# A change to a kernel

A Trainium2 kernel in Tile for eight cores. Each change is traced through the code before it is run; then its result is given, and at the end why.

## The inputs

From the reference program:

~~~python
D_MODEL = 1024
BATCH = 1
SEQ = 1024
DEPTH = 1
GRID_W = 64
N_META = 16
EPS = 1e-6
NA_HEADS = 8
NA_HEAD_DIM = 64
NA_WIDTH = NA_HEADS * NA_HEAD_DIM
NA_WIN_H = 8
NA_WIN_W = 16
HG_HEADS = 4
HG_DK = 128
HG_DV = 128
HG_KDIM = HG_HEADS * HG_DK
HG_VDIM = HG_HEADS * HG_DV
HG_CHUNK = 16
D_FF = 4 * D_MODEL
IN_SPLIT = (NA_WIDTH, NA_WIDTH, NA_WIDTH,
            HG_KDIM, HG_KDIM, HG_KDIM, HG_VDIM, HG_VDIM,
            D_MODEL, D_MODEL)
IN_COLS = sum(IN_SPLIT)
kernel_name = "hybrid_natten_hgrn2_griffin_block"
_drawn_inputs = setup_float32
def setup_float32(seed: int = 0) -> dict:
    key = jax.random.key(0)
    ks = jax.random.split(key, 14)
    f32 = jnp.float32
    nrm = lambda k, shape, s: jax.random.normal(k, shape, f32) * s
    return {
        "x": nrm(ks[0], (BATCH, SEQ, D_MODEL), 1.0),
        "meta_tokens": nrm(ks[1], (N_META, D_MODEL), 1.0),
        "w_in": nrm(ks[2], (DEPTH, D_MODEL, IN_COLS), D_MODEL ** -0.5),
        "w_na_out": nrm(ks[3], (DEPTH, NA_WIDTH, D_MODEL), NA_WIDTH ** -0.5),
        "w_hg_out": nrm(ks[4], (DEPTH, HG_VDIM, D_MODEL), HG_VDIM ** -0.5),
        "w_o": nrm(ks[5], (DEPTH, D_MODEL, D_MODEL), D_MODEL ** -0.5),
        "w_up": nrm(ks[6], (DEPTH, D_MODEL, D_FF), D_MODEL ** -0.5),
        "w_down": nrm(ks[7], (DEPTH, D_FF, D_MODEL), D_FF ** -0.5),
        "norm_mix": 1.0 + nrm(ks[8], (DEPTH, D_MODEL), 0.05),
        "norm_mlp": 1.0 + nrm(ks[9], (DEPTH, D_MODEL), 0.05),
        "norm_final": 1.0 + nrm(ks[10], (D_MODEL,), 0.05),
        "hg_norm": 1.0 + nrm(ks[11], (DEPTH, HG_VDIM), 0.05),
        "na_rpb": nrm(ks[12], (DEPTH, NA_HEADS, 2 * NA_WIN_H - 1, 2 * NA_WIN_W - 1), 0.1),
        "hg_lb_logits": nrm(ks[13], (2, DEPTH + 1, HG_KDIM), 0.5),
    }
def setup_float32(seed=0):
    import zlib
    import numpy as np
    out = dict(_drawn_inputs(seed))
    spreads = {}
    factors = {'hg_norm': 3.246, 'na_rpb': 8.0, 'hg_lb_logits': 3.418}
    for name, (base, spread) in spreads.items():
        noise = np.random.default_rng([zlib.crc32(name.encode()), seed]).standard_normal(out[name].shape)
        drawn = base * np.exp(spread * noise) if base else spread * noise
        out[name] = __import__('jax').numpy.asarray(drawn.astype(out[name].dtype))
    for name, factor in factors.items():
        out[name] = (out[name] * factor).astype(out[name].dtype)
    return out
def setup_inputs():
    return {k: jnp.asarray(v).astype(jnp.bfloat16) for k, v in setup_float32(0).items()}
~~~

## The kernel

This version passes the check below.

~~~python
import numpy as np
import ml_dtypes
import concourse.bass as bass
from concourse import mybir
from concourse.replica_groups import PhysicalAddress, get_dma_mask_from_physical, logical_to_physical_core_id
AF = mybir.ActivationFunctionType
OP = mybir.AluOpType
AX = mybir.AxisListType
BF = mybir.dt.bfloat16
F32 = mybir.dt.float32
U16 = mybir.dt.uint16
GROUPS = [list(range(8))]
EPS = 1e-6
NEG = -1e30
NSLAB = 11
KT_RANGE = [(0, 4), (0, 4), (0, 5), (1, 6), (2, 7), (3, 8), (4, 8), (4, 8)]
def input_shard_spec():
    return {}
def _tables():
    b = ml_dtypes.bfloat16
    eye = np.eye(128, dtype=np.float32)
    w = np.arange(64)[None, :, None]
    c = np.arange(64)[None, None, :]
    d = np.arange(31)[:, None, None]
    g = (w - c + 15 == d).astype(np.float32).reshape(31, 4096)
    jr = np.zeros((15, 17), np.float32)
    for j in range(15):
        jr[j, 1 + j] = 1
    small = np.zeros((2, 128, 78), np.float32)
    for a in range(2):
        for cc in range(64):
            st = min(max(cc - 8, 0), 48)
            for ww in range(64):
                if not (st <= ww < st + 16):
                    small[:, a * 64 + cc, ww] = NEG
        for j in range(10):
            if not (-4 <= (j - 4) - a <= 3):
                small[:, a * 64:(a + 1) * 64, 64 + j] = NEG
    p = np.arange(128)
    msk = np.zeros((2, 128, 6, 32), np.uint16)
    s = np.arange(128)[:, None] % 32
    t = np.arange(32)[None, :]
    for dr in range(2):
        small[dr, :, 74] = 1 - dr
        small[dr, :, 75] = (p // 32) % 2 == dr
        small[dr, :, 76] = (p // 64) % 2 == dr
        msk[dr, :, 0] = (s == t)
        for i, h in enumerate((1, 2, 4, 8, 16)):
            es, et = (s // h) % 2, (t // h) % 2
            msk[dr, :, 1 + i] = (s // (2 * h) == t // (2 * h)) & (es == dr) & (et == 1 - dr)
    return eye.astype(b), g.astype(b), jr.astype(b), small.astype(b), msk
def kernel(tc, ins, outs):
    nc = tc.nc
    out = outs[0]
    perm_np, g_np, jr_np, small_np, msk_np = _tables()
    permd = nc.inline_tensor(perm_np, name="c_perm")
    gd = nc.inline_tensor(g_np, name="c_g")
    jrd = nc.inline_tensor(jr_np, name="c_jr")
    smalld = nc.inline_tensor(small_np, name="c_small")
    mskd = nc.inline_tensor(msk_np, name="c_msk")
    pid = nc.partition_id()
    dirv = pid % 2
    hd = pid // 2
    x = ins["x"][0]
    w_in = ins["w_in"][0]
    wv = w_in.rearrange("(k p) f -> p k f", p=128)
    from contextlib import ExitStack
    with ExitStack() as es:
        es.enter_context(tc.manual_schedule())
        P1 = es.enter_context(tc.sbuf_pool(name="p1", bufs=1))
        slabs = es.enter_context(tc.sbuf_pool(name="slabs", bufs=NSLAB))
        ps = es.enter_context(tc.psum_pool(name="ps", bufs=2))
        PA = es.enter_context(tc.sbuf_pool(name="pa", bufs=1))
        early = ExitStack()
        P2 = early.enter_context(tc.sbuf_pool(name="p2", bufs=1))
        wk = early.enter_context(tc.sbuf_pool(name="wk", bufs=2))
        sm = P1
        def psum(shape, dt, tag, bufs):
            return ps.tile(shape, dt, tag=tag, name="ps_" + tag, bufs=bufs)
        def mm_t():
            return psum([128, 512], F32, "mm", 2)
        nhalf = P1.tile([128, 8], F32, name="nhalf")
        nc.gpsimd.memset(nhalf[:], -0.5)
        perm = P1.tile([128, 128], BF, name="perm")
        xo = P1.tile([128, 1024], BF, name="xo")
        nc.sync.dma_start(out=xo[:], in_=x[bass.ds(pid * 128, 128), :])
        wg = [None] * 5
        wgv = [wv[:, :, 3584 + 512 * j: 4096 + 512 * j] for j in range(5)]
        wg[0] = slabs.tile([128, 8, 512], BF, tag="slab", name="slab", bufs=NSLAB)
        nc.scalar.dma_start(out=wg[0][:, 0:2], in_=wgv[0][:, 0:2])
        aT = PA.tile([128, 8, 8, 128], BF, name="aT", tag="aT")
        aTd = aT[:].rearrange("p r k t -> p r (k t)")
        gather = ExitStack()
        cc = gather.enter_context(tc.collective(replica_groups=GROUPS, shared_outs=[aTd], sems=1))
        nc.sync.dma_start(out=perm[:], in_=permd[:, :])
        I_ = perm[:]
        dumm = P1.tile([128, 512], BF, name="dumm")
        nc.vector.memset(dumm[:], 0.0)
        warm = P1.tile([128, 1], F32, name="warm")
        nc.scalar.activation(warm[:], nhalf[:, 0:1], AF.Tanh)
        gl = P1.tile([18, 128], BF, name="gl")
        nc.scalar.dma_start(out=gl[0:8, :], in_=ins["norm_mix"][0].rearrange("(k p) -> k p", p=128))
        nc.scalar.dma_start(out=gl[8:16, :], in_=ins["norm_mlp"][0].rearrange("(k p) -> k p", p=128))
        nc.scalar.dma_start(
            out=gl[16:18, :], in_=ins["hg_lb_logits"][bass.ds(dirv, 1), :, bass.ds(hd * 128, 128)].rearrange("o l p -> (o l) p"))
        wp = mm_t()
        for i in range(8):
            nc.tensor.matmul(wp[:], lhsT=dumm[:, 0:128], rhs=dumm[:], start=True, stop=True)
        wz = P2.tile([128, 8, 128], BF, name="wz")
        wq = P2.tile([128, 8, 128], BF, name="wq")
        wvi = P2.tile([128, 8, 192], BF, name="wvi")
        wqk = P2.tile([128, 8, 128], BF, name="wqk")
        jr = P2.tile([15, 17], BF, name="jr")
        nc.sync.dma_start(out=jr[:], in_=jrd[:, :])
        G = P2.tile([31, 64, 64], BF, name="G", tag="G")
        rpb = P2.tile([15, 31], BF, name="rpb")
        nc.sync.dma_start(out=rpb[:], in_=ins["na_rpb"][0][bass.ds(pid, 1), :, :].rearrange("o p f -> p (o f)"))
        nc.sync.dma_start(out=G[:], in_=gd[:, :].rearrange("p (w c) -> p w c", c=64))
        nc.sync.dma_start(out=wg[0][:, 2:8], in_=wgv[0][:, 2:8])
        nc.sync.dma_start(out=wz[:], in_=wv[:, :, bass.ds(2048 + dirv * 512 + hd * 128, 128)])
        small = P1.tile([128, 78], BF, name="small")
        nc.sync.dma_start(out=small[:], in_=smalld[bass.ds(dirv, 1), :, :].rearrange("o p f -> p (o f)"))
        msk = P2.tile([128, 6, 32], U16, name="msk")
        nc.sync.dma_start(out=msk[:], in_=mskd[bass.ds(dirv, 1), :, :, :].rearrange("o p a b -> p (o a) b"))
        xm = P2.tile([16, 1024], BF, name="xm")
        nc.sync.dma_start(out=xm[:], in_=ins["meta_tokens"][:, :])
        def slab(src, shape):
            t = slabs.tile(shape, BF, tag="slab", name="slab", bufs=NSLAB)
            nc.sync.dma_start(out=t[:], in_=src)
            return t
        def wg_slab(j):
            wg[j] = slab(wgv[j], [128, 8, 512])
        D = P2.tile([128, 8, 32], BF, name="D")
        nc.gpsimd.memset(D[:], 0.0)
        VI = P2.tile([128, 8, 193], BF, name="VI")
        nc.gpsimd.memset(VI[:, :, 192:193], 1.0)
        VIm = P2.tile([128, 193], BF, name="VIm")
        nc.gpsimd.memset(VIm[:], 0.0)
        nc.gpsimd.memset(VIm[:16, 192:193], 1.0)
        qT = P2.tile([128, 1024], BF, name="qT")
        kT = P2.tile([128, 1040], BF, name="kT")
        nc.vector.memset(qT[64:128, :], 0.0)
        nc.vector.memset(kT[64:128, :], 0.0)
        pes = {nk: [P2.tile([128, nk * 128 + 128], BF, name="pe%d%d" % (nk, b)) for b in range(2)] for nk in (4, 5)}
        for nk in (4, 5):
            for t in pes[nk]:
                nc.gpsimd.memset(t[:, nk * 128:], 0.0)
        glT = P1.tile([128, 18], F32, name="glT")
        gmix, gmlp, lg = glT[:, 0:8], glT[:, 8:16], glT[:, 16:18]
        aTo = P2.tile([128, 8, 128], BF, name="aTo")
        aTm = P2.tile([128, 8, 16], BF, name="aTm")
        def rstd_of(ms, n, parts, name):
            v = P1.tile([128, 4], F32, tag="ms", name="ms", bufs=4)
            r = P1.tile([128, 4], F32, tag="rs", name="rs", bufs=6)
            nc.gpsimd.tensor_scalar(out=v[:parts, :n], in0=ms, scalar1=EPS, scalar2=None, op0=OP.add)
            nc.gpsimd.tensor_tensor(out=r[:parts, :n], in0=v[:parts, :n], in1=nhalf[:parts, :n], op=OP.pow)
            return r
        def mean_sq(dst, src, parts, on_act):
            junk = wk.tile([128, 1024], BF, tag="junk%d" % on_act, name="junk", bufs=1)
            if on_act:
                nc.scalar.activation(junk[:parts, :], src, AF.Square, scale=1.0 / 32, accum_out=dst)
            else:
                nc.vector.scalar_tensor_tensor(out=junk[:parts, :], in0=src, scalar=1.0 / 1024, in1=src,
                                               op0=OP.mult, op1=OP.mult, accum_out=dst)
        ssqx = P2.tile([128, 9], F32, name="ssqx")
        def own_tokens():
            junk = wk.tile([128, 1024], BF, tag="junk1", name="junk", bufs=1)
            nc.scalar.activation(junk[:, 0:512], xo[:, 0:512], AF.Square, scale=1.0 / 32, accum_out=ssqx[:, 0:1])
            nc.vector.scalar_tensor_tensor(out=junk[:, 512:1024], in0=xo[:, 512:1024], scalar=1.0 / 1024, in1=xo[:, 512:1024],
                                           op0=OP.mult, op1=OP.mult, accum_out=ssqx[:, 1:2])
            v = P1.tile([128, 4], F32, tag="ms", name="ms", bufs=4)
            r = P1.tile([128, 4], F32, tag="rs", name="rs", bufs=6)
            nc.gpsimd.tensor_scalar(out=v[:, 0:1], in0=ssqx[:, 0:1], scalar1=ssqx[:, 1:2], scalar2=EPS, op0=OP.add, op1=OP.add)
            nc.gpsimd.tensor_tensor(out=r[:, 0:1], in0=v[:, 0:1], in1=nhalf[:, 0:1], op=OP.pow)
            tp0 = psum([128, 18], BF, "tp", 1)
            nc.tensor.transpose(tp0[:], gl[:], perm[:18, :18])
            nc.vector.tensor_copy(glT[:], tp0[:])
            bias_rows()
            xs = P2.tile([128, 1024], BF, name="xs")
            for hh in range(2):
                sl = slice(hh * 512, hh * 512 + 512)
                nc.vector.tensor_scalar(out=xs[:, sl], in0=xo[:, sl], scalar1=r[:, 0:1], scalar2=None, op0=OP.mult)
            tps = []
            for hh in range(2):
                tp = psum([128, 4, 128], BF, ("tp", "hg")[hh], 1)
                for k in range(4):
                    nc.tensor.transpose(tp[:, k, :], xs[:, (4 * hh + k) * 128:(4 * hh + k + 1) * 128], I_)
                tps.append(tp)
            nc.vector.tensor_tensor(out=aTo[:, 0:4, :], in0=tps[0][:], in1=gmix[:, 0:4].unsqueeze(2).to_broadcast([128, 4, 128]), op=OP.mult)
            for k in (6, 7):
                nc.scalar.activation(aTo[:, k, :], tps[1][:, k - 4, :], AF.Copy, scale=gmix[:, k:k + 1])
            nc.vector.tensor_tensor(out=aTo[:, 4:6, :], in0=tps[1][:, 0:2, :], in1=gmix[:, 4:6].unsqueeze(2).to_broadcast([128, 2, 128]), op=OP.mult)
        def x_meta_stat():
            mean_sq(ssqx[:16, 8:9], xm[:], 16, True)
            r = rstd_of(ssqx[:16, 8:9], 1, 16, "m")
            nc.vector.tensor_scalar(out=xm[:], in0=xm[:], scalar1=r[:16, 0:1], scalar2=None, op0=OP.mult)
        def gather_tokens():
            (recv,) = cc.sems
            inc = cc.remote_dma_broadcast_einops(aTd, aTo[:].rearrange("p k t -> p (k t)"), remote_sem=recv, repeat="R p f -> S p R f")
            nc.gpsimd.memset(wq[:, 0, 0:1], 0.0)
            x_meta_stat()
            cc.wait_inc(recv, inc, acquire=[aTd])
            gather.close()
        def x_meta():
            p = psum([128, 8, 16], BF, "tp", 1)
            for k in range(8):
                nc.tensor.transpose(p[:, k, :], xm[:, k * 128:(k + 1) * 128], perm[:16, :16])
            nc.vector.tensor_tensor(out=aTm[:], in0=p[:], in1=gmix.unsqueeze(2).to_broadcast([128, 8, 16]), op=OP.mult)
        a_c = P2.tile([128, 1], F32, name="a_c")
        na_c = P2.tile([128, 1], F32, name="na_c")
        oma = P2.tile([128, 1], F32, name="oma")
        dl = P2.tile([128, 1], F32, name="dl")
        def gate_consts():
            nc.vector.tensor_tensor(out=dl[:], in0=lg[:, 0:1], in1=lg[:, 1:2], op=OP.subtract)
            nc.scalar.activation(dl[:], dl[:], AF.Tanh, scale=0.5)
            nc.vector.tensor_scalar(out=a_c[:], in0=dl[:], scalar1=-0.25, scalar2=0.25, op0=OP.mult, op1=OP.add)
            nc.vector.tensor_scalar(out=na_c[:], in0=a_c[:], scalar1=-1.0, scalar2=None, op0=OP.mult)
            nc.vector.tensor_scalar(out=oma[:], in0=a_c[:], scalar1=-1.0, scalar2=1.0, op0=OP.mult, op1=OP.add)
        f = P2.tile([128, 1040], F32, name="f")
        K = P2.tile([128, 1040], BF, name="K")
        q2 = P2.tile([128, 1024], BF, name="q2")
        Q = P2.tile([128, 1024], BF, name="Q")
        def proj(p, w, g):
            for k in range(8):
                nc.tensor.matmul(p[:], lhsT=w[:, k, :], rhs=aT[:, 4 * g:4 * g + 4, k, :], start=(k == 0), stop=(k == 7))
        def zfk(p, c0, n):
            sl = slice(c0, c0 + n)
            th = wk.tile([128, 512], F32, tag="th", name="th", bufs=3)
            nc.scalar.activation(th[:, :n], p[:, :n], AF.Tanh, scale=0.5)
            nc.vector.tensor_scalar(out=f[:, sl], in0=th[:, :n], scalar1=a_c[:], scalar2=oma[:], op0=OP.mult, op1=OP.add)
            nc.gpsimd.tensor_scalar(out=K[:, sl], in0=th[:, :n], scalar1=na_c[:], scalar2=a_c[:], op0=OP.mult, op1=OP.add)
        def qfin(p, g):
            sl = slice(g * 512, g * 512 + 512)
            tq = wk.tile([128, 512], F32, tag="th", name="tq", bufs=3)
            nc.scalar.activation(tq[:], p[:], AF.Tanh, scale=0.5)
            nc.vector.scalar_tensor_tensor(out=q2[:, sl], in0=tq[:], scalar=1.0, in1=p[:], op0=OP.add, op1=OP.mult)
            nc.vector.tensor_tensor(out=Q[:, sl], in0=q2[:, sl], in1=f[:, sl], op=OP.mult)
        FQ = []
        def fill(us):
            while us > 0 and FQ:
                try:
                    us -= next(FQ[0])
                except StopIteration:
                    FQ.pop(0)
        def half(gen, n):
            for _ in range(n):
                yield next(gen)
        def upto(n):
            while len(FQ) > n:
                fill(0.01)
        def values(j):
            p = mm_t()
            for tt in range(2):
                for k in range(8):
                    nc.tensor.matmul(p[:, tt * 192:(tt + 1) * 192], lhsT=aT[:, 2 * j + tt, k, :],
                                     rhs=wvi[:, k, :], start=(k == 0), stop=(k == 7))
                    if tt * k < 7:
                        yield 0.1
            nc.scalar.activation(VI[:, 2 * j:2 * j + 2, 0:192], p[:, 0:384].rearrange("p (a b) -> p a b", a=2), AF.Copy)
            yield 0.1
        def zqk_meta():
            p = mm_t()
            for k in range(8):
                nc.tensor.matmul(p[:, 0:16], lhsT=wz[:, k, :], rhs=aTm[:, k, :], start=(k == 0), stop=(k == 7))
            for k in range(8):
                nc.tensor.matmul(p[:, 16:32], lhsT=wqk[:, k, :], rhs=aTm[:, k, :], start=(k == 0), stop=(k == 7))
            zfk(p, 1024, 16)
            nc.scalar.activation(kT[0:64, 1024:1040], p[64:128, 16:32], AF.Copy)
            yield 0.45
        def values_meta():
            p = mm_t()
            for k in range(8):
                nc.tensor.matmul(p[:16, 0:192], lhsT=aTm[:, k, :], rhs=wvi[:, k, :], start=(k == 0), stop=(k == 7))
                if k < 7:
                    yield 0.1
            nc.scalar.activation(VIm[:16, 0:192], p[:16, 0:192], AF.Copy)
            yield 0.1
        def qk(c0, n):
            p = mm_t()
            for k in range(8):
                nc.tensor.matmul(p[:, :n], lhsT=wqk[:, k, :],
                                 rhs=aT[:, c0 // 128:c0 // 128 + 4, k, :], start=(k == 0), stop=(k == 7))
                if k < 7:
                    yield n / 2000
            nc.scalar.activation(qT[0:64, c0:c0 + n], p[0:64, :n], AF.Copy, scale=0.125)
            nc.scalar.activation(kT[0:64, c0:c0 + n], p[64:128, :n], AF.Copy)
            yield n / 2000
        R = P2.tile([31, 17], BF, name="R")
        def bias_rows():
            p = psum([128, 512], F32, "hg", 1)
            nc.tensor.matmul(p[:31, 0:17], lhsT=rpb[:], rhs=jr[:], start=True, stop=True)
            nc.vector.tensor_copy(R[:], p[:31, 0:17])
        def bias_tables():
            tb = psum([128, 64, 16], F32, "S", 2)
            for w_ in range(64):
                for a in range(2):
                    nc.tensor.matmul(tb[64 * a:64 * a + 64, w_, :], lhsT=G[:, w_, :], rhs=R[:, 1 - a:17 - a], start=True, stop=True,
                                     skip_group_check=True)
                if w_ < 63:
                    yield 0.055
            nc.vector.tensor_tensor(out=T2[:], in0=tb[:].rearrange("p w m -> p m w"),
                                    in1=small[:, 0:64].unsqueeze(1).to_broadcast([128, 16, 64]), op=OP.add)
            nc.vector.tensor_tensor(out=T2i[:], in0=T2[:, 3:13, :], in1=small[:, 64:74].unsqueeze(2).to_broadcast([128, 10, 64]), op=OP.add)
            yield 0.02
        T2 = P2.tile([128, 16, 64], BF, name="T2")
        T2i = P2.tile([128, 10, 64], BF, name="T2i")
        fl = P2.tile([128, 3], F32, name="fl")
        src = dirv
        dst = dirv * (-1) + 1
        Fs = [f] + [P2.tile([128, 1024 >> (l + 1)], F32, name="F%d" % (l + 1)) for l in range(7)]
        tag = ("hg", "tp")
        def tree_ps(g, l, n):
            t = psum([128, 512], F32, tag[g], 1)[:, 0:4 * n] if l % 2 else psum([128, 1024], F32, "S", 2)[:, 0:4 * n]
            return t.rearrange("p (a b) -> p a b", a=4)
        def small_level(g, rhs, mi):
            pl = tree_ps(g, mi, 32)
            for c in range(4):
                for j in range(4):
                    o = g * 512 + c * 128 + 32 * j
                    nc.tensor.matmul(pl[32 * j:32 * j + 32, c, :], lhsT=K[:, o:o + 32], rhs=rhs[:, o:o + 32],
                                     start=True, stop=True, skip_group_check=True)
            return lambda: nc.vector.copy_predicated(D[:, 4 * g:4 * g + 4, :], msk[:, mi, :].unsqueeze(1).to_broadcast([128, 4, 32]), pl[:])
        def level(g, l):
            if l < 0:
                return small_level(g, q2, 0)()
            h = 1 << l
            n = 512 >> l
            cs = slice(4 * g, 4 * g + 4)
            post = None
            if h <= 16:
                post = small_level(g, Q, 1 + l)
            elif h == 32:
                for j in range(4):
                    nc.vector.tensor_copy(A[32 * j:32 * j + 32, cs, 32 * j:32 * j + 32], D[32 * j:32 * j + 32, cs, :])
                pl = tree_ps(g, 6, 32)
                for c in range(4):
                    for j in range(4):
                        o = g * 512 + c * 128
                        nc.tensor.matmul(pl[32 * j:32 * j + 32, c, :], lhsT=K[:, o + 32 * j:o + 32 * j + 32],
                                         rhs=Q[:, o + 32 * (j ^ 1):o + 32 * (j ^ 1) + 32], start=True, stop=True, skip_group_check=True)
                for j in range(4):
                    nc.scalar.activation(A[32 * j:32 * j + 32, cs, 32 * (j ^ 1):32 * (j ^ 1) + 32], pl[32 * j:32 * j + 32, :, :], AF.Copy,
                                         scale=fl[32 * j:32 * j + 32, 1:2])
            else:
                pl = tree_ps(g, 7, 64)
                for c in range(4):
                    for b in range(2):
                        o = g * 512 + c * 128
                        nc.tensor.matmul(pl[64 * b:64 * b + 64, c, :], lhsT=K[:, o + 64 * b:o + 64 * b + 64],
                                         rhs=Q[:, o + 64 * (1 - b):o + 64 * (1 - b) + 64], start=True, stop=True, skip_group_check=True)
                for b in range(2):
                    nc.scalar.activation(A[64 * b:64 * b + 64, cs, 64 * (1 - b):64 * (1 - b) + 64], pl[64 * b:64 * b + 64, :, :], AF.Copy,
                                         scale=fl[64 * b:64 * b + 64, 2:3])
            nb = 512 // (2 * h)
            sl = slice(g * 512, g * 512 + 512)
            qv = Q[:, sl].rearrange("p (b u h) -> p b u h", u=2, h=h)
            kv = K[:, sl].rearrange("p (b u h) -> p b u h", u=2, h=h)
            fv = Fs[l][:, g * n:g * n + n].rearrange("p (b u) -> p b u", u=2)
            def upd(eng, v, ui, fi):
                vu = v[:, :, bass.ds(ui, 1), :]
                eng.tensor_tensor(out=vu, in0=vu, in1=fv[:, :, bass.ds(fi, 1)].unsqueeze(3).to_broadcast([128, nb, 1, h]), op=OP.mult)
            upd(nc.gpsimd, kv, src, dst)
            upd(nc.vector, qv, dst, src)
            if post:
                post()
            nc.vector.tensor_tensor(out=Fs[l + 1][:, g * n // 2:g * n // 2 + n // 2], in0=fv[:, :, 0], in1=fv[:, :, 1], op=OP.mult)
        def meta_state():
            fm = P2.tile([128, 16], F32, name="fm")
            nc.gpsimd.tensor_copy(fm[:], f[:, 1024:1040])
            n = 16
            for l in range(4):
                h = 1 << l
                kv = K[:, 1024:1040].rearrange("p (b u h) -> p b u h", u=2, h=h)
                fv = fm[:, 0:n].rearrange("p (b u) -> p b u", u=2)
                nc.gpsimd.tensor_tensor(out=kv[:, :, 0, :], in0=kv[:, :, 0, :], in1=fv[:, :, 1:2].to_broadcast([128, n // 2, h]), op=OP.mult)
                if l < 3:
                    fn = P2.tile([128, n // 2], F32, name="fm%d" % l)
                    nc.gpsimd.tensor_tensor(out=fn[:], in0=fv[:, :, 0], in1=fv[:, :, 1], op=OP.mult)
                    fm = fn
                    n //= 2
        PS = f[:, 0:1024].rearrange("p (c v) -> p c v", c=8)
        S = [P2.tile([128, 128], F32, name="S%d" % c, tag="Sst", bufs=3) for c in range(1)]
        KTm = P2.tile([16, 128], BF, name="KTm")
        def state0():
            tp = psum([128, 128], BF, "hg", 1)
            nc.tensor.transpose(tp[:16, :], K[:, 1024:1040], I_)
            nc.vector.tensor_copy(KTm[:], tp[:16, :])
        def state0b():
            p = psum([128, 512], F32, "tp", 1)
            nc.tensor.matmul(p[:, 0:128], lhsT=KTm[:], rhs=VIm[:16, 0:128], start=True, stop=True)
            nc.vector.tensor_scalar(out=S[0][:], in0=p[:, 0:128], scalar1=fl[:, 0:1], scalar2=None, op0=OP.mult)
            nc.scalar.activation(Sb[:, bass.ds(dirv * 7, 1), :], S[0][:].unsqueeze(1), AF.Copy)
        def kt(g):
            tp = psum([128, 4, 128], BF, tag[g], 1)
            for c in range(4):
                nc.tensor.transpose(tp[:, c, :], K[:, g * 512 + c * 128:g * 512 + (c + 1) * 128], I_)
            nc.vector.tensor_copy(KT[:, 4 * g:4 * g + 4, :], tp[:])
        def states():
            pl = psum([128, 8, 128], F32, "S", 2)
            for c in range(8):
                nc.tensor.matmul(pl[:, c, :], lhsT=KT[:, c, :], rhs=VI[:, c, 0:128], start=True, stop=True, skip_group_check=True)
            for g in range(2):
                nc.scalar.activation(PS[:, 4 * g:4 * g + 4, :], pl[:, 4 * g:4 * g + 4, :], AF.Copy)
            last = S[0][:].unsqueeze(1)
            for j in range(7):
                c = j + dirv * (7 - 2 * j)
                slot = PS[:, bass.ds(c, 1), :]
                dec = wk.tile([128, 128], F32, name="dec", tag="dec", bufs=1)
                nc.gpsimd.tensor_tensor(out=dec[:].unsqueeze(1), in0=last, in1=Fs[7][:, bass.ds(c, 1)].unsqueeze(2).to_broadcast([128, 1, 128]), op=OP.mult)
                nc.gpsimd.tensor_tensor(out=slot, in0=slot, in1=dec[:].unsqueeze(1), op=OP.add)
                last = slot
            yield 0.6
        def states_bf():
            nc.scalar.activation(Sb[:, bass.ds(dst, 7), :], PS[:, bass.ds(src, 7), :], AF.Copy)
            yield 0.01
        shg = P1.tile([128, 8, 128], BF, name="shg")
        def scan_out(g):
            p = psum([128, 4, 128], F32, "mm", 2)
            for j in range(4):
                c = 4 * g + j
                nc.tensor.matmul(p[:, j, :], lhsT=A[:, c, :], rhs=VI[:, c, 0:128], start=True, stop=False, skip_group_check=True)
                nc.tensor.matmul(p[:, j, :], lhsT=Q[:, c * 128:(c + 1) * 128], rhs=Sb[:, c, :], start=False, stop=True, skip_group_check=True)
                if j < 3:
                    yield 0.14
            nc.vector.tensor_copy(shg[:, 4 * g:4 * g + 4, :], p[:])
            yield 0.14
        sna = P1.tile([128, 8, 64], BF, name="sna")
        at = {}
        def att_a(i):
            t0, t1 = KT_RANGE[i]
            nk = t1 - t0
            wkeys = nk * 128
            sp = psum([128, 1024], F32, "S", 2)
            qs = qT[:, i * 128:(i + 1) * 128]
            tbl = T2i if nk == 5 else T2
            m0 = 0 if nk == 5 else 2 * t0 - 2 * i + 7
            nc.tensor.matmul(sp[:, 0:512], lhsT=I_, rhs=tbl[:, m0:m0 + 8, :], start=True, stop=False, skip_group_check=True)
            if nk == 5:
                nc.tensor.matmul(sp[:, 512:640], lhsT=I_, rhs=tbl[:, 8:10, :], start=True, stop=False, skip_group_check=True)
            nc.tensor.matmul(sp[:, 0:512], lhsT=qs, rhs=kT[:, t0 * 128:t0 * 128 + 512], start=False, stop=True, skip_group_check=True)
            if nk == 5:
                nc.tensor.matmul(sp[:, 512:640], lhsT=qs, rhs=kT[:, t0 * 128 + 512:t0 * 128 + 640], start=False, stop=True, skip_group_check=True)
            nc.tensor.matmul(sp[:, wkeys:wkeys + 16], lhsT=qs, rhs=kT[:, 1024:1040], start=(nk == 4), stop=True, skip_group_check=True)
            nmx = wk.tile([128, 1], F32, tag="nmx", name="nmx", bufs=3)
            nc.vector.tensor_reduce(out=nmx[:], in_=sp[:, 0:wkeys + 16], op=OP.max, axis=AX.X, negate=True)
            pe = pes[nk][i % 2]
            nc.scalar.activation(pe[:, 0:wkeys + 16], sp[:, 0:wkeys + 16], AF.Exp, bias=nmx[:])
            at[i] = pe
        def att_b(i):
            t0, t1 = KT_RANGE[i]
            nk = t1 - t0
            wkeys = nk * 128
            pe = at[i]
            bank = psum([128, 1024], BF, tag[i % 2], 1)
            tp = bank[:, 0:768].rearrange("p (a b) -> p a b", a=6)
            for j in range(nk):
                nc.tensor.transpose(tp[:, j, :], pe[:, j * 128:(j + 1) * 128], I_)
            nc.tensor.transpose(tp[:, nk, :], pe[:, wkeys:wkeys + 128], I_)
            pT = wk.tile([128, 6, 128], BF, tag="pT", name="pT", bufs=2)
            nc.vector.tensor_copy(pT[:, 0:nk, :], tp[:, 0:nk, :])
            nc.scalar.activation(pT[:, nk, :], tp[:, nk, :], AF.Copy)
            at[i] = (pT, bank)
        def att_c(i):
            t0, t1 = KT_RANGE[i]
            nk = t1 - t0
            pT, bank = at[i]
            p = bank[:, 768:1024].bitcast(F32)
            for j in range(nk):
                nc.tensor.matmul(p[:, 0:65], lhsT=pT[:, j, :], rhs=VI[:, t0 + j, 128:193], start=(j == 0), stop=False, skip_group_check=True)
            nc.tensor.matmul(p[:, 0:65], lhsT=pT[:, nk, :], rhs=VIm[:, 128:193], start=False, stop=True, skip_group_check=True)
            rc = wk.tile([128, 1], F32, tag="rc", name="rc", bufs=3)
            nc.vector.reciprocal(rc[:], p[:, 64:65])
            nc.vector.tensor_scalar(out=sna[:, i, :], in0=p[:, 0:64], scalar1=rc[:], scalar2=None, op0=OP.mult)
        Gg = P1.tile([128, 512], BF, name="Gg")
        g2 = P2.tile([128, 512], F32, name="g2")
        gt = P1.tile([128, 2048], BF, name="gt")
        def gate(j):
            p = mm_t()
            if j == 0:
                for k in range(8):
                    nc.tensor.matmul(p[:], lhsT=aTo[:, k, :], rhs=wg[j][:, k, :], start=(k == 0), stop=(k == 7))
                    if k < 7:
                        yield 0.26
                tg = wk.tile([128, 512], F32, tag="th", name="tg", bufs=3)
                nc.scalar.activation(tg[:], p[:], AF.Tanh, scale=0.5)
                nc.vector.scalar_tensor_tensor(out=g2[:], in0=tg[:], scalar=1.0, in1=p[:], op0=OP.add, op1=OP.mult)
            else:
                for q in range(4):
                    for k in range(8):
                        nc.tensor.matmul(p[:, q * 128:(q + 1) * 128], lhsT=wg[j][:, k, q * 128:(q + 1) * 128], rhs=aTo[:, k, :],
                                         start=(k == 0), stop=(k == 7))
                        if q * k < 21:
                            yield 0.066
                nc.scalar.activation(gt[:, (j - 1) * 512:j * 512], p[:], AF.Tanh, scale=0.5)
            yield 0.066
        rna = P1.tile([128, 8, 64], BF, name="rna")
        rhg = P1.tile([128, 8, 128], BF, name="rhg")
        xch = ExitStack()
        xcc = []
        def a2a(dst, src, k, behind):
            cc = xcc[0]
            inc = cc.remote_dma_broadcast_einops(dst[:], src[:], remote_sem=cc.sems[k], rearrange="R p S f -> S p R f")
            nc.gpsimd.memset(behind, 0.0)
            cc.wait_inc(cc.sems[k], inc, acquire=[dst[:]])
        ons = []
        def recurrent():
            rv = rhg[:].rearrange("p (h d) f -> p d h f", d=2)
            po = wk.tile([128, 4, 128], F32, name="po", tag="po", bufs=1)
            nc.gpsimd.tensor_tensor(out=po[:], in0=rv[:, 0, :, :], in1=rv[:, 1, :, :], op=OP.add)
            return po
        def rec2(po):
            ogs = wk.tile([128, 4, 128], F32, name="ogs", tag="th", bufs=3)
            nc.scalar.activation(ogs[:], po[:], AF.Square)
            oG = wk.tile([128, 4, 128], F32, name="oG", tag="th", bufs=3)
            nc.vector.tensor_tensor(out=oG[:].rearrange("p h f -> p (h f)"), in0=po[:].rearrange("p h f -> p (h f)"), in1=Gg[:], op=OP.mult)
            return ogs, oG
        def rec3(ogs):
            ssq4 = P1.tile([128, 4], F32, name="ssq4")
            nc.vector.tensor_reduce(out=ssq4[:], in_=ogs[:], op=OP.add, axis=AX.X)
            v4 = P1.tile([128, 4], F32, name="v4")
            r4 = P1.tile([128, 4], F32, name="r4")
            nc.gpsimd.tensor_scalar(out=v4[:], in0=ssq4[:], scalar1=16.0 / 512, scalar2=16 * EPS, op0=OP.mult, op1=OP.add)
            nc.gpsimd.tensor_tensor(out=r4[:], in0=v4[:], in1=nhalf[:, 0:4], op=OP.pow)
            return r4
        def rec4(oG, r4):
            on = P2.tile([128, 4, 128], BF, name="on")
            nc.vector.tensor_tensor(out=on[:], in0=oG[:], in1=r4[:, 0:4].unsqueeze(2).to_broadcast([128, 4, 128]), op=OP.mult)
            ons.append(on)
        def recurrent2():
            on = ons[0]
            ohT = P2.tile([128, 4, 128], BF, name="ohT")
            tp = psum([128, 4, 128], BF, "mm", 2)
            for k in range(4):
                nc.tensor.transpose(tp[:, k, :], on[:, k, :], I_)
            nc.vector.tensor_copy(ohT[:], tp[:])
            return ohT
        def recurrent3(ohT):
            for hh in range(2):
                sl = slice(hh * 512, hh * 512 + 512)
                yh = mm_t()
                for q in range(4):
                    for k in range(4):
                        nc.tensor.matmul(yh[:, q * 128:(q + 1) * 128], lhsT=whg[:, k, (4 * hh + q) * 128:(4 * hh + q + 1) * 128],
                                         rhs=ohT[:, k, :], start=(k == 0), stop=(k == 3))
                        if q * k < 9:
                            yield 0.066
                nc.vector.scalar_tensor_tensor(out=m2[:, sl], in0=gt[:, 1024 + hh * 512:1536 + hh * 512], scalar=1.0, in1=yh[:],
                                               op0=OP.add, op1=OP.mult)
                yield 0.066
        m2 = P1.tile([128, 1024], F32, name="m2")
        xoT = P1.tile([128, 1024], BF, name="xoT")
        xTg = P1.tile([128, 1024], F32, name="xTg")
        gmh = P1.tile([128, 8], F32, name="gmh")
        def x_own_T():
            tp = psum([128, 8, 128], BF, "mm", 2)
            for k in range(8):
                nc.tensor.transpose(tp[:, k, :], xo[:, k * 128:(k + 1) * 128], I_)
                if k < 7:
                    yield 0.066
            nc.vector.tensor_copy(xoT[:], tp[:].rearrange("p a b -> p (a b)"))
            nc.gpsimd.tensor_tensor(out=xTg[:].rearrange("p (a b) -> p a b", a=8), in0=xoT[:].rearrange("p (a b) -> p a b", a=8),
                                    in1=gmlp.unsqueeze(2).to_broadcast([128, 8, 128]), op=OP.mult)
            nc.gpsimd.tensor_scalar(out=gmh[:], in0=gmlp, scalar1=0.5, scalar2=None, op0=OP.mult)
            yield 0.066
        def send_hg():
            w2 = PA.tile([128, 2, 8, 512], BF, name="w2", tag="aT")
            a2a(rhg, shg, 0, w2[:, 0, 0, 0:1])
            for j in range(2):
                nc.sync.dma_start(out=w2[:, j], in_=wuv[:, :, 512 * j + 1536:512 * j + 2048])
                wup.append(w2[:, j])
            wup.append(slab(wuv[:, :, 2560:3072], [128, 8, 512]))
            nc.gpsimd.tensor_tensor(out=Gg[:], in0=g2[:], in1=hgn[:], op=OP.mult)
            yield 0.01
        if True:
            FQ.append(bias_tables())
            own_tokens()
            gather_tokens()
            xcc.append(xch.enter_context(tc.collective(replica_groups=GROUPS, shared_outs=[rhg[:], rna[:]], sems=2)))
            nc.gpsimd.tensor_copy(fl[:], small[:, 74:77])
            gate_consts()
        nc.sync.dma_start(out=wq[:], in_=wv[:, :, bass.ds(1536 + hd * 128, 128)])
        nc.sync.dma_start(out=wqk[:, :, 0:64], in_=wv[:, :, bass.ds(pid * 64, 64)])
        nc.sync.dma_start(out=wqk[:, :, 64:128], in_=wv[:, :, bass.ds(512 + pid * 64, 64)])
        nc.sync.dma_start(out=wvi[:, :, 0:128], in_=wv[:, :, bass.ds(3072 + hd * 128, 128)])
        nc.sync.dma_start(out=wvi[:, :, 128:192], in_=wv[:, :, bass.ds(1024 + pid * 64, 64)])
        hgn = P1.tile([128, 512], BF, name="hgn")
        nc.sync.dma_start(out=hgn[:], in_=ins["hg_norm"][0:1, :].to_broadcast([128, 512]))
        gfin = P1.tile([128, 1024], BF, name="gfin")
        nc.sync.dma_start(out=gfin[:], in_=ins["norm_final"][:].unsqueeze(0).to_broadcast([128, 1024]))
        wg_slab(3)
        wg_slab(4)
        whg = slab(ins["w_hg_out"][0].rearrange("(k p) f -> p k f", p=128), [128, 4, 1024])
        wg_slab(1)
        wg_slab(2)
        wna = slab(ins["w_na_out"][0].rearrange("(k p) f -> p k f", p=128), [128, 4, 1024])
        wov = ins["w_o"][0].rearrange("(k p) f -> p k f", p=128)
        wo = [slab(wov[:, 4 * j:4 * j + 4, :], [128, 4, 1024]) for j in range(2)]
        wuv = ins["w_up"][0].rearrange("(k p) f -> p k f", p=128)
        wup = [slab(wuv[:, :, 512 * j:512 * j + 512], [128, 8, 512]) for j in range(3)]
        upto(0)
        AKS = P2.tile([128, 3, 8, 128], BF, name="AKS", tag="G")
        A, KT, Sb = AKS[:, 0], AKS[:, 1], AKS[:, 2]
        FQ += [gate(0)]
        upto(0)
        x_meta()
        FQ += [x_own_T()]
        upto(0)
        pz = mm_t()
        proj(pz, wz, 0)
        zfk(pz, 0, 512)
        pq = mm_t()
        proj(pq, wq, 0)
        qfin(pq, 0)
        pz = mm_t()
        proj(pz, wz, 1)
        zfk(pz, 512, 512)
        level(0, -1)
        level(0, 0)
        pq = mm_t()
        proj(pq, wq, 1)
        level(0, 1)
        qfin(pq, 1)
        FQ += [qk(0, 512), qk(512, 512), values(0), zqk_meta(), values(1), values_meta(), values(2), values(3)]
        fill(0.8 if i < 5 else 0.5)
        level(0, 2)
        fill(0.5)
        level(1, -1)
        fill(0.6)
        level(0, 3)
        fill(0.5)
        level(1, 0)
        for l in range(4, 7):
            fill(0.5)
            level(0, l)
            fill(0.5)
            level(1, l - 3)
        for l in range(4, 7):
            fill(0.9)
            level(1, l)
            if l == 5:
                kt(0)
        meta_state()
        fill(0.9)
        kt(1)
        upto(2)
        g1, g3, g4 = gate(1), gate(3), gate(4)
        FQ += [half(g3, 15), states(), g3, g4, states_bf(), scan_out(0), half(g1, 8), scan_out(1), send_hg(), g1, gate(2)]
        rec = {}
        for i in range(10):
            if i < 8:
                att_a(i)
            if i == 9:
                FQ.append(recurrent3(recurrent2()))
            if i == 1:
                state0()
            fill(0.8 if i < 5 else 0.5)
            if i == 1:
                state0b()
            if i == 6:
                rec["po"] = recurrent()
            if i == 7:
                rec["r4"] = rec3(rec["s"][0])
            if 0 < i < 9:
                att_b(i - 1)
                fill(0.8 if i < 5 else 0.5)
            if i == 6:
                rec["s"] = rec2(rec["po"])
            if i == 8:
                rec4(rec["s"][1], rec["r4"])
            if i > 1:
                if i == 2:
                    upto(10)
                att_c(i - 2)
        t = slabs.tile([128, 8, 512], BF, tag="slab", name="slab", bufs=NSLAB)
        a2a(rna, sna, 1, t[:, 0, 0:1])
        xch.close()
        nc.sync.dma_start(out=t[:], in_=wuv[:, :, 3072:3584])
        wup.append(t)
        wup.append(slab(wuv[:, :, 3584:4096], [128, 8, 512]))
        fill(100)
        wp = mm_t()
        def dummies(n):
            for _ in range(n):
                nc.tensor.matmul(wp[:], lhsT=dumm[:, 0:128], rhs=dumm[:], start=True, stop=True)
        dummies(2)
        early.close()
        P3 = es.enter_context(tc.sbuf_pool(name="p3", bufs=1, reuse_waits="tile"))
        wk = P3
        wdv = ins["w_down"][0].rearrange("(k p) f -> p k f", p=128)
        wdn = []
        for j in range(3):
            t = P3.tile([128, 4, 1024], BF, name="wdn%d" % j)
            nc.sync.dma_start(out=t[:], in_=wdv[:, 4 * j:4 * j + 4, :])
            wdn.append(t)
        wdn += [slab(wdv[:, 4 * j:4 * j + 4, :], [128, 4, 1024]) for j in range(3, 8)]
        onT = P3.tile([128, 4, 128], BF, name="onT")
        pv = psum([128, 4, 128], BF, "tp", 1)
        for k in range(4):
            nc.tensor.transpose(pv[:, k, :], rna[:, 2 * k:2 * k + 2, :].rearrange("p a b -> p (a b)"), I_)
        nc.scalar.activation(onT[:], pv[:], AF.Copy)
        dummies(2)
        mixT = P3.tile([128, 1024], BF, name="mixT")
        for hh in range(2):
            yn = psum([128, 512], F32, ("tp", "hg")[hh], 1)
            for q in range(4):
                for k in range(4):
                    nc.tensor.matmul(yn[:, q * 128:(q + 1) * 128], lhsT=wna[:, k, (4 * hh + q) * 128:(4 * hh + q + 1) * 128],
                                     rhs=onT[:, k, :], start=(k == 0), stop=(k == 3))
            sls = [slice(hh * 512 + v * 256, hh * 512 + v * 256 + 256) for v in range(2)]
            m1s = [P3.tile([128, 256], F32, name="m1", tag="m1", bufs=4) for v in range(2)]
            for v in range(2):
                nc.vector.scalar_tensor_tensor(out=m1s[v][:], in0=gt[:, sls[v]], scalar=1.0, in1=yn[:, v * 256:v * 256 + 256], op0=OP.add, op1=OP.mult)
            nc.vector.tensor_tensor(out=mixT[:, sls[0]], in0=m1s[0][:], in1=m2[:, sls[0]], op=OP.add)
            nc.gpsimd.tensor_tensor(out=mixT[:, sls[1]], in0=m1s[1][:], in1=m2[:, sls[1]], op=OP.add)
        hps = [psum([128, 2, 4, 128], F32, "S", 2) for _ in range(2)]
        hp = [hps[c // 4][:, (c % 4) // 2, c % 2, :] for c in range(8)]
        mT = P3.tile([128, 8, 128], BF, name="mT")
        for kk in range(2):
            for c in range(8):
                for k in range(4 * kk, 4 * kk + 4):
                    nc.tensor.matmul(hp[c], lhsT=wo[kk][:, k % 4, c * 128:(c + 1) * 128], rhs=mixT[:, k * 128:(k + 1) * 128],
                                     start=(k == 0 and c % 2 == 0), stop=(k == 7), skip_group_check=True)
                if kk == 1 and c % 4 == 3:
                    for d in range(c - 3, c + 1):
                        nc.vector.scalar_tensor_tensor(out=mT[:, d, :], in0=hp[d], scalar=gmh[:, d:d + 1], in1=xTg[:, d * 128:(d + 1) * 128],
                                                       op0=OP.mult, op1=OP.add)
        h = P3.tile([128, 1024], BF, name="h")
        hT = P3.tile([128, 1024], BF, name="hT")
        u2 = P3.tile([128, 32, 128], BF, name="u2")
        hs = P3.tile([128, 1], F32, name="hs")
        r2 = P3.tile([128, 1], F32, name="r2")
        for j in range(8):
            p = mm_t()
            for k0 in ((0, 4) if j == 0 else (0,)):
                for q in range(4):
                    for k in range(k0, k0 + 4 if j == 0 else 8):
                        nc.tensor.matmul(p[:, q * 128:(q + 1) * 128], lhsT=wup[j][:, k, q * 128:(q + 1) * 128], rhs=mT[:, k, :],
                                         start=(k == 0 and (j > 0 or q == 0)), stop=(k == 7), skip_group_check=(j == 0))
            r = P3.tile([128, 512], F32, tag="relu", name="relu", bufs=2)
            nc.scalar.activation(r[:], p[:], AF.Relu)
            nc.vector.tensor_tensor(out=u2[:, 4 * j:4 * j + 4, :].rearrange("p a b -> p (a b)"), in0=r[:], in1=r[:], op=OP.mult)
            if j == 0:
                for b in range(4):
                    sl = slice(b * 256, b * 256 + 256)
                    nc.vector.scalar_tensor_tensor(out=hT[:, sl], in0=hps[b // 2][:, b % 2, 0:2, :].rearrange("p a b -> p (a b)"), scalar=0.5,
                                                   in1=xoT[:, sl], op0=OP.mult, op1=OP.add)
            if j == 2:
                tp = psum([128, 1024], BF, "tp", 1)
                for c in range(8):
                    nc.tensor.transpose(tp[:, c * 128:(c + 1) * 128], hT[:, c * 128:(c + 1) * 128], I_)
                junk = P3.tile([128, 1024], BF, tag="junk", name="junk", bufs=1)
                nc.scalar.activation(h[:], tp[:], AF.Copy)
                nc.scalar.activation(junk[:], h[:], AF.Square, scale=1.0 / 32, accum_out=hs[:])
        nc.vector.tensor_scalar(out=r2[:], in0=hs[:], scalar1=EPS, scalar2=None, op0=OP.add)
        nc.vector.reciprocal(r2[:], r2[:])
        every = P3.tile([128, 8, 1024], BF, name="every")
        rfs = P3.tile([128, 8], F32, name="rfs")
        nc.gpsimd.memset(every[:], 0.0)
        nc.gpsimd.memset(rfs[:], 0.0)
        hg = P3.tile([128, 1024], BF, name="hg")
        h2 = m2
        fs = P3.tile([128, 4], F32, name="fs")
        fv = P3.tile([128, 1], F32, name="fv")
        rf = P3.tile([128, 1], F32, name="rf")
        dps = [psum([128, 512], F32, "tp", 1), psum([128, 512], F32, "S", 2), psum([128, 512], F32, "S", 2)]
        pieces = [(0, 512), (512, 384), (896, 128)]
        with tc.collective(replica_groups=GROUPS, shared_outs=[every[:], rfs[:]], sems=5) as cc:
            def to_first(dst, src, sem, sent, most=16, late=()):
                for arm in tc.SwitchCoreId([mybir.EngineType.Pool]):
                    rank = arm.logical % 8
                    here = arm.logical - rank
                    def phys(r):
                        return logical_to_physical_core_id(here + r, node_id_4=arm.node_id_4, trn_type="TRN2")
                    def lanes(r):
                        m = get_dma_mask_from_physical(phys(r), phys(0))
                        kept = [b for b in range(16) if m >> b & 1][:most]
                        return sum(1 << b for b in kept)
                    if rank:
                        pa = PhysicalAddress.from_phys(phys(0), node_id=arm.node_id_4)
                        cc.remote_dma(dst(rank), src, remote_sem=sem, dma_engine_mask=lanes(rank), pid=pa.pnc, routing_id=pa.rid,
                                      local_sem=sent)
                        counts[arm].append(lanes(rank).bit_count())
                        if late:
                            cc.wait_inc(sent, sum(counts[arm]), acquire_for_writing=late, block_collective=True)
                    else:
                        cc.wait_entry_barrier(synchronizes=[dst(r) for r in range(1, 8)])
                        cc.wait_inc(sem, sum(lanes(r).bit_count() for r in range(1, 8)), acquire=[dst(r) for r in range(1, 8)])
            counts = [[] for _ in range(512)]
            def down(i, js):
                c0, n = pieces[i]
                for j in js:
                    for q in range(4):
                        nc.tensor.matmul(dps[i][:, 0:n], lhsT=u2[:, 4 * j + q, :], rhs=wdn[j][:, q, c0:c0 + n],
                                         start=(j == 0 and q == 0), stop=(j == 7 and q == 3))
            for j in range(4):
                for i in range(3):
                    down(i, [j])
            for i, (c0, n) in enumerate(pieces):
                sl = slice(c0, c0 + n)
                dp = dps[i][:, 0:n]
                down(i, range(4, 8))
                nc.vector.scalar_tensor_tensor(out=h2[:, sl], in0=dp, scalar=r2[:], in1=h[:, sl], op0=OP.mult, op1=OP.add)
                junk = P3.tile([128, 512], BF, tag="junk2", name="junk2", bufs=1)
                nc.scalar.activation(junk[:, 0:n], h2[:, sl], AF.Square, scale=1.0 / 32, accum_out=fs[:, i:i + 1])
                nc.vector.tensor_tensor(out=hg[:, sl], in0=h2[:, sl], in1=gfin[:, sl], op=OP.mult)
                if i == 1:
                    nc.vector.scalar_tensor_tensor(out=fs[:, 3:4], in0=fs[:, 0:1], scalar=EPS, in1=fs[:, 1:2], op0=OP.add, op1=OP.add)
                to_first(lambda r, sl=sl: every[:, r, sl], hg[:, sl], cc.sems[i], cc.sems[4])
            nc.vector.tensor_tensor(out=fv[:], in0=fs[:, 2:3], in1=fs[:, 3:4], op=OP.add)
            nc.gpsimd.tensor_tensor(out=rf[:], in0=fv[:], in1=nhalf[:, 0:1], op=OP.pow)
            to_first(lambda r: rfs[:, r:r + 1], rf[:], cc.sems[3], cc.sems[4], most=4, late=[hg[:], rf[:]])
        outv = out[0].rearrange("(r p) f -> p r f", p=128)
        fo = P3.tile([128, 1024], BF, name="fo")
        nc.vector.tensor_scalar(out=fo[:], in0=hg[:], scalar1=rf[:], scalar2=None, op0=OP.mult)
        nc.sync.dma_start(out=outv[:, 0], in_=fo[:])
        for r in range(1, 8):
            if r % 3 == 2:
                nc.scalar.activation(every[:, r], every[:, r], AF.Copy, scale=rfs[:, r:r + 1])
            else:
                nc.vector.tensor_scalar(out=every[:, r], in0=every[:, r], scalar1=rfs[:, r:r + 1], scalar2=None, op0=OP.mult)
            nc.sync.dma_start(out=outv[:, r], in_=every[:, r])
~~~

## The check

Each version is built for the chip and then run in the instruction-level simulator with its race detector on. The run must end, and the outputs must be finite and agree with the reference within bounds. A version can fail by a data race, a semaphore race, a deadlock, NaN or inf, wrong values, a read of memory that it has not written, or a refusal by the build. The simulator fills memory that was never written with NaN and refuses most reads of bytes that still belong to an earlier tile. Tile gives a tile its slot at its first write; tiles of one tag take their slots in the order in which the code first writes them, while other ready work may be reordered; a deadlock over slots is found when the kernel is built.

## Change 1, to the kernel above

~~~diff
--- before.py
+++ after.py
@@ -640,21 +640,22 @@
             if l == 5:
                 kt(0)
         meta_state()
-        fill(0.9)
+        upto(0)
         kt(1)
-        upto(2)
         g1, g3, g4 = gate(1), gate(3), gate(4)
-        FQ += [half(g3, 15), states(), g3, g4, states_bf(), scan_out(0), half(g1, 8), scan_out(1), send_hg(), g1, gate(2)]
+        FQ += [half(g3, 12), states(), g3, g4, half(g1, 10), states_bf(), scan_out(0), half(g1, 10), scan_out(1), send_hg(), g1, gate(2)]
         rec = {}
         for i in range(10):
             if i < 8:
                 att_a(i)
+            if i == 0:
+                state0()
+            if i == 8:
+                rec4(rec["s"][1], rec["r4"])
             if i == 9:
-                FQ.append(recurrent3(recurrent2()))
-            if i == 1:
-                state0()
+                FQ.append(recurrent3(rec["oh"]))
             fill(0.8 if i < 5 else 0.5)
-            if i == 1:
+            if i == 0:
                 state0b()
             if i == 6:
                 rec["po"] = recurrent()
@@ -666,10 +667,8 @@
             if i == 6:
                 rec["s"] = rec2(rec["po"])
             if i == 8:
-                rec4(rec["s"][1], rec["r4"])
+                rec["oh"] = recurrent2()
             if i > 1:
-                if i == 2:
-                    upto(10)
                 att_c(i - 2)
         t = slabs.tile([128, 8, 512], BF, tag="slab", name="slab", bufs=NSLAB)
         a2a(rna, sna, 1, t[:, 0, 0:1])
~~~

### Trace

1. The hunks in order.
 - `fill(0.9)` becomes `upto(0)` before `kt(1)`, and `upto(2)` after it goes. This touches the leftover fillers (mm PSUM slots, VI, VIm, qT, kT).
 - The filler list: `half(g3, 15)` becomes 12, a new `half(g1, 10)` is placed before `states_bf()`, and the later `half(g1, 8)` becomes 10. This touches tag "mm" (2 slots), tag "S" and wg[1], wg[3].
 - `state0()` moves from trip 1 to trip 0, before that trip's `fill`; tag "hg", KTm.
 - `rec4` moves ahead of the fill of trip 8; `on`.
 - `recurrent3(rec["oh"])` at trip 9, with `recurrent2()` now at the end of trip 8; tag "mm", ohT.
 - `state0b()` moves from trip 1 to trip 0, still after the fill; tag "tp", S[0], Sb.
 - `upto(10)` at trip 2 is removed.

2. Drain. `upto(0)` loops `while len(FQ) > 0`, so the qk, values, zqk_meta and values_meta generators all end before `kt(1)`. All eight VI chunks are then written in code order. Does the lost `upto(10)` expose `att_c(0)`, which reads VI[0..3]? No: `upto(0)` has already emitted values(0) to values(3) in full. `meta_state()` still precedes the drain; its inputs f[:, 1024:1040] and K[:, 1024:1040] come from zqk_meta, the fourth of eight generators. The unchanged `fill` calls before it spend 0.5 to 0.9 each, and nothing in this hunk touches them.

3. Filler list by count. It now has 12 entries: half g3, states, g3, g4, half g1, states_bf, scan_out(0), half g1, scan_out(1), send_hg, g1, gate(2). Gate(3) takes the `else` branch and yields 0.066 after each matmul while `q * k < 21`. For q=0 and q=1 that holds for all eight k, so its first 16 matmuls yield. The half of 12 therefore spends 12 × 0.066 = 0.792.

4. Trip 0 by hand. FQ held nothing before the list was added, so its head is the half of g3. `att_a(0)` emits its S-tag scores, then `state0()` transposes the 16 meta columns of K and copies them to KTm. Next comes `fill(0.8 if i < 5 else 0.5)` with i = 0, hence 0.8. The queued budget is tested by `while us > 0 and FQ`.
 After 11 yields us = 0.8 − 0.726 = 0.074. After the 12th, us = 0.8 − 0.792 = 0.008, which is still positive; float rounding is many orders smaller. The loop calls `next` on the half again, which raises StopIteration and is popped. us is unchanged at 0.008, so the loop calls `next` on the new head, `states()`.

5. What `states()` does in that call. Its body has a single yield, `yield 0.6`, at the end, so the one `next` emits everything: eight matmuls into `pl`, two ScalarE copies to PS, then `last = S[0][:].unsqueeze(1)` and at j = 0 `nc.gpsimd.tensor_tensor(out=dec..., in0=last, ...)`. After the yield us = 0.008 − 0.6 < 0 and the fill ends.
 Who has written S[0] by then? The only writer is `nc.vector.tensor_scalar(out=S[0][:], in0=p[:, 0:128], ...)` in `state0b()`. Its call is guarded by `if i == 0:` and stands after this fill. S is a tile of P2 with its own tag "Sst", and no memset or DMA names it. So the GpSimd multiply reads S[0] ahead of its first write.

6. Could dependency tracking turn the order round? Tile tracks accesses in the order in which the code makes them: a read traced first and a write traced later make a write-after-read edge, which holds the write behind the read. So no semaphore makes `dec` wait for `state0b`; the edge points the other way. A tile also receives its slot only at its first write, and here there is none before the read.

7. Could the old timing show that the count was meant to be different? With 15 yields the half spends 0.99, more than one fill of 0.8. With `state0b()` then in trip 1, any values left by `upto(2)` went first as well. With 12 the half leaves 0.008 over, and one positive crumb is enough to start `states()`. The other operands are ready: KT from kt(0) and kt(1), VI from the drain, and Fs[7] from level(0,6) and level(1,6). S[0] alone is missing.

8. The "mm" slots after the new half of g1. The first-write order is g3, g4, g1, scan_out(0), scan_out(1). When scan_out(1) starts, g1 still holds its bank, with its last matmuls queued later on TensorE. Does scan_out(1) need g1's slot? If it takes the free slot that scan_out(0) gave back through the copy to `shg`, it runs. The language's slot allocation is from a free pool, so this closes on that reading. `half(g1, 10)` twice consumes 20 of g1's 32 matmuls, and the bare `g1` finishes the rest.

9. The tail. `rec4` at trip 8 reads `rec["s"]` from trip 6 and `rec["r4"]` from trip 7, both earlier in code. `recurrent2()` at the end of trip 8 reads `ons[0]`, appended by `rec4` in the same trip, and `rec["oh"]` is set before trip 9 reads it. No name is missing here. The moved transposes go to "mm" while at most one gate is open, so a second bank exists.

10. Weighing. The certain fault is the read of S[0] by `states()` in trip 0's fill, which follows from 12 × 0.066 < 0.8 on every schedule, since the code order is fixed in Python. It comes before the tail. Bytes of S[0] that were never written go into `dec` and from there into the chained states. The forecast is a refused or NaN-filled read of a tile not yet written, met at that GpSimd instruction rather than at the output.

Verdict before the run: it reads memory that it has not written, or goes out of bounds (chance of passing: 3 in 100).

### Result

The version read memory that it had not written, or went out of bounds.

~~~text
concourse.bass_interp.WorkerFailure: Worker process crashed during simulation: 1 (exit code 1), 2 (exit code 1), 3 (exit code 1), 4 (exit code 1), 5 (exit code 1), 6 (exit code 1), 7 (exit code 1), 8 (exit code 1)
Worker 1 raised RuntimeError: Attempt to read data for sbuf tensor S0_210 (id: 56) accessed memory that's uninitialized
(The other workers' errors are in this exception's `raised`, and on stderr.)
~~~

## Trying a fix

Step 5 found this fault: `S0_210` is the tile `S[0]`, read by `states()` in trip 0's fill ahead of `state0b()`. A repair can keep that fill inside the half of g3; one more yield, in the miscounted `half(g3, 12)`, does so.

~~~diff
--- before.py
+++ after.py
@@ -644,5 +644,5 @@
         kt(1)
         g1, g3, g4 = gate(1), gate(3), gate(4)
-        FQ += [half(g3, 12), states(), g3, g4, half(g1, 10), states_bf(), scan_out(0), half(g1, 10), scan_out(1), send_hg(), g1, gate(2)]
+        FQ += [half(g3, 13), states(), g3, g4, half(g1, 10), states_bf(), scan_out(0), half(g1, 10), scan_out(1), send_hg(), g1, gate(2)]
         rec = {}
         for i in range(10):
~~~

Thirteen yields spend 0.858, so the fill of 0.8 ends before `states()` and `state0b()` writes S[0] first. The work up to `send_hg()` costs about 7.28 and trip 5 brings the budget past that, before `recurrent()` in trip 6. The risk is tag "mm": g1 keeps a bank across both scan outputs, so scan_out(1) needs the slot that scan_out(0) freed. A strict rotation would deadlock at the build; a free pool would not. Chance of passing: 83 in 100.

The patched version passed the check.

The pass confirms that thirteen yields keep trip 0's fill out of `states()` until `state0b()` has written S[0]; the patched version was not run on a chip. The patch cures the fault by emission order and gives up no part of the change, but it still rests on budget arithmetic. Calling `state0b()` before that fill would make the order independent of the count; no run tested this. The pass also shows no slot deadlock at scan_out(1).

## Why change 1 failed

The rule is that emission order decides: a read emitted before the tile's first write gets no wait for it, and the later write is only held behind the read. It comes from the code and the message. In the first kernel the value fillers left by `upto(2)` and a half of 15 (0.99) stood ahead of `states()`, with only the fill of trip 0 and the first fill of trip 1 before `state0b()`. A chip would be harmed: the multiply would take whatever bytes lay in the slot into every chained state (not run).

The trace in hindsight. Steps 4 and 5 decided it and hold. The counts hold too: the remainder of 0.008, 12 list entries, zqk_meta fourth of eight, 20 of g1's 32 matmuls. Step 1 wrongly lists qT and kT among the leftovers: the last writer of qT, the second `qk`, and that of kT, zqk_meta, are both done after 6.146 of budget, and the fills before this hunk spend at least 7.8. Nothing in the verdict turns on that. Step 8 rested on a reading of slot allocation and step 9 on the count of open gates. The patched version keeps those lines with the same `half(g1, 10)` placement, and its pass settles both doubts. No second fault showed.

To carry over. When a change alters filler lengths or empties a budgeted filler queue, run the budget by hand down to the remainder: any positive crumb starts the next generator, and all its code up to its first yield must read only tiles that code emitted earlier has written.
